# A change to a kernel

A Trainium2 kernel in raw Bass. Each change is traced through the code before it is run; then its result is given, and at the end why.

## The inputs

From the reference program:

~~~python
D_MODEL = 2048
BATCH = 1
SEQ = 256
DEPTH = 2
DEC_BATCH = 8
DEC_SEQ = 4
PAST_LEN = 2048
PAGE_SIZE = 128
MIX_WIDTH = D_MODEL
SWA_WIDTH = MIX_WIDTH // 2
RET_WIDTH = MIX_WIDTH - SWA_WIDTH
SWA_HEADS = 8
SWA_KV_HEADS = 2
SWA_HEAD_DIM = SWA_WIDTH // SWA_HEADS
WINDOW = 128
BLOCK = WINDOW
RET_HEADS = 4
RET_KEY_DIM = RET_WIDTH // RET_HEADS
RET_VAL_DIM = RET_WIDTH // RET_HEADS
RET_CHUNK = 128
ROPE_BASE = 10000.0
N_BUCKETS = 32
MAX_DISTANCE = 128
EPS = 1e-6
_FF_RAW = -(-8 * D_MODEL // 3)
D_FF = -(-_FF_RAW // 256) * 256
_SEG = (SWA_HEADS * SWA_HEAD_DIM, SWA_KV_HEADS * SWA_HEAD_DIM, SWA_KV_HEADS * SWA_HEAD_DIM,
        RET_HEADS * RET_KEY_DIM, RET_HEADS * RET_KEY_DIM, RET_HEADS * RET_VAL_DIM, RET_WIDTH)
IN_COLS = sum(_SEG)
SPLITS = tuple(int(s) for s in np.cumsum(_SEG)[:-1])
kernel_name = "hymba_swa_sink_retention_decode_step"
_drawn_inputs = setup_inputs
def setup_inputs(seed: int = 0) -> dict:
    key = jax.random.key(seed)
    ks = jax.random.split(key, 16)
    f32 = jnp.float32
    kv_shape = (DEPTH, DEC_BATCH, WINDOW, SWA_KV_HEADS, SWA_HEAD_DIM)
    return {
        "x_prompt": jax.random.normal(ks[0], (BATCH, SEQ, D_MODEL), f32),
        "x_sample": jax.random.normal(ks[1], (DEC_BATCH, DEC_SEQ, D_MODEL), f32),
        "cache_k_win": jax.random.normal(ks[2], kv_shape, f32),
        "cache_v_win": jax.random.normal(ks[3], kv_shape, f32),
        "state_ret": 0.5 * jax.random.normal(ks[4], (DEPTH, DEC_BATCH, RET_HEADS, RET_KEY_DIM, RET_VAL_DIM), f32),
        "rel_bias": 0.5 * jax.random.normal(ks[5], (N_BUCKETS, SWA_HEADS), f32),
        "w_in": jax.random.normal(ks[6], (DEPTH, D_MODEL, IN_COLS), f32) * D_MODEL ** -0.5,
        "sinks": 0.5 * jax.random.normal(ks[7], (DEPTH, SWA_HEADS), f32),
        "w_o": jax.random.normal(ks[8], (DEPTH, MIX_WIDTH, D_MODEL), f32) * MIX_WIDTH ** -0.5,
        "norm_mix": 1.0 + 0.05 * jax.random.normal(ks[9], (DEPTH, D_MODEL), f32),
        "norm_ffn": 1.0 + 0.05 * jax.random.normal(ks[10], (DEPTH, D_MODEL), f32),
        "w_gate_up": jax.random.normal(ks[11], (DEPTH, D_MODEL, 2 * D_FF), f32) * D_MODEL ** -0.5,
        "w_down": jax.random.normal(ks[12], (DEPTH, D_FF, D_MODEL), f32) * D_FF ** -0.5,
        "norm_final": 1.0 + 0.05 * jax.random.normal(ks[13], (D_MODEL,), f32),
    }
def setup_inputs(seed=0):
    import zlib
    import numpy as np
    out = dict(_drawn_inputs(seed))
    spreads = {}
    factors = {'sinks': 6.715}
    for name, (base, spread) in spreads.items():
        noise = np.random.default_rng([zlib.crc32(name.encode()), seed]).standard_normal(out[name].shape)
        drawn = base * np.exp(spread * noise) if base else spread * noise
        out[name] = __import__('jax').numpy.asarray(drawn.astype(out[name].dtype))
    for name, factor in factors.items():
        out[name] = (out[name] * factor).astype(out[name].dtype)
    return out
~~~

## The kernel

This version passes the check below. Parts that the changes do not touch are left out, as marked.

~~~python
from contextlib import ExitStack
import concourse.bass as bass
from concourse import mybir
F32 = mybir.dt.float32
F32R = mybir.dt.float32r
ACT = mybir.ActivationFunctionType
ALU = mybir.AluOpType
AX = mybir.AxisListType
P = 128
D_MODEL = 2048
DEPTH = 2
NP = 256
DB = 8
DT = 4
NS = DB * DT
T = NP + NS
KT = D_MODEL // P
D_FF = 5632
FT = D_FF // P
HEADS = 8
KV = 2
WIN = 128
RH = 4
EPS = 1e-6
SCALE = float(P) ** -0.5
KSCALE = float(256) ** -0.5
PAIR = 2 * P
IN_K, IN_V, IN_QR, IN_KR, IN_VR, IN_GR = 1024, 1280, 1536, 2560, 3584, 4608
COPIES = P // NS
R_IN, R_O, R_FFN, R_DOWN = 0, 22, 30, 74
ROUNDS = 98
P_IN, P_O, P_FFN, P_DOWN = 0, 22, 30, 74
PAIRS_PER_ACC = 41
FULL = (4, 4, 4, 4)
DOWN_ROUNDS = (FULL, FULL, (4, 4, 2, 2))
CREDIT = 2
X_PIECES = ((0, 2), (2, 4), (4, 8), (8, 12), (12, 16))
LEAD = 3
GLEAD = 6
OWN = 4
XLEN = 3 * P
TABLES = {}
# ... lines 43 to 48 left out
TABLE_COLS = _at
FIRST_COLS = TABLES["cos"][0]
BANK_USES = {
# ... lines 52 to 59 left out
BANK_OF = {n: b for uses in BANK_USES.values() for n, b in uses}
def _count(part, bank):
    return sum(1 for _, b in BANK_USES[part] if b == bank)
def use_number(name, layer, group=0):
    bank = BANK_OF[name]
    part = next(k for k, uses in BANK_USES.items() if name in dict(uses))
    names = [n for n, b in BANK_USES[part] if b == bank]
    pre, grp, post = (_count(k, bank) for k in ("pre", "group", "post"))
    at = layer * (pre + RH * grp + post) + names.index(name)
    if part == "group":
        return at + group * grp + pre
    if part == "post":
        return at + pre + RH * grp
    return at
def hybrid_trunk(nc, xT, cache_kT, cache_k, cache_v, state, rel_bias, w_in, sinks, sinksT, w_o, gainsT, w_gate_up,
                 w_down, tables, onehot, yT, new_kp, new_vp, new_rp, new_ks, new_vs, new_rs):
    bias_line = nc.dram_tensor("bias_line", (HEADS, XLEN), F32)
    bias_rows = nc.dram_tensor("bias_rows", (HEADS, P, XLEN), F32)
    with ExitStack() as ctx:
        def sb(name, shape, dt=F32):
            return ctx.enter_context(nc.sbuf_tensor(name, shape, dt))
        def sem(name):
            return ctx.enter_context(nc.semaphore(name))
        x_res = sb("x_res", [P, KT, T])
        xg_hi = sb("xg_hi", [P, KT, T], F32R)
        xg_lo = sb("xg_lo", [P, KT, T], F32R)
# ... lines 86 to 89 left out
        gains = sb("gains", [P, 2 * DEPTH + 1, KT])
# ... lines 91 to 95 left out
        pair_tmp = sb("pair_tmp", [P, 2, T])
# ... lines 97 to 103 left out
        scratch0 = nc.sbuf_base
        hid_hi = sb("hid_hi", [P, FT - KT, T], F32R)
        hid_lo = sb("hid_lo", [P, FT - KT, T], F32R)
        scratch_end = nc.sbuf_base
        at = [scratch0]
        def over(name, shape, dt=F32):
            size = 4
            for n in shape[1:]:
                size *= n
            t = nc.alloc_sbuf_tensor_at(name, shape, dt, offset=at[0])
            at[0] += (size + 31) // 32 * 32
            assert at[0] <= scratch_end, (name, at[0] - scratch_end)
            return t
        qT = over("qT", [P, HEADS, T])
        biasT = over("biasT", [P, 2, NP])
        kcT = over("kcT", [P, 4, P])
        vc = over("vc", [P, 2, PAIR])
        state_o = nc.alloc_sbuf_tensor_at("state_o", [P, PAIR], F32, offset=at[0])
        samp_o = nc.alloc_sbuf_tensor_at("samp_o", [P, P], F32, offset=at[0])
        samp_p = over("samp_p", [P, P + NS])
        samp_pT = over("samp_pT", [P, P])
# ... lines 125 to 129 left out
        rot_tmp = over("rot_tmp", [P, 2, T])
        k_copies = nc.alloc_sbuf_tensor_at("k_copies", [P, 2, P], F32, offset=at[0])
        v_copies = nc.alloc_sbuf_tensor_at("v_copies", [P, 2, P], F32, offset=at[0] + 2 * P * 4)
        gate = over("gate", [P, 2, T])
        kr_tok = over("kr_tok", [P, 2, PAIR])
        vr_tok = over("vr_tok", [P, 2, PAIR])
        k_stack = over("k_stack", [P, PAIR], F32R)
        v_stack = over("v_stack", [P, PAIR], F32R)
        pT = nc.alloc_sbuf_tensor_at("pT", [P, NP + P], F32, offset=at[0])
        ret_sT = over("ret_sT", [P, NP + P + NS])
        cos_std = over("cos_std", [P, T])
        sin_std = over("sin_std", [P, T])
        k_own = nc.alloc_sbuf_tensor_at("k_own", [P, OWN, PAIR], F32R, offset=at[0])
        q_head = over("q_head", [P, 2, NP])
        at[0] += (OWN * PAIR - 2 * NP) * 4
        q_own = nc.alloc_sbuf_tensor_at("q_own", [P, 2, DB * (NS + DT)], F32, offset=at[0])
        probs = [over(f"probs{h}", [P, NP + P]) for h in range(2)]
        stats = over("stats", [P, 24])
        setup_squares = nc.alloc_sbuf_tensor_at("setup_squares", [P, KT, T], F32, offset=scratch0)
        setup_xg = nc.alloc_sbuf_tensor_at("setup_xg", [P, KT // 2, T], F32, offset=scratch0 + KT * T * 4)
        setup_hot = nc.alloc_sbuf_tensor_at("setup_hot", [33, XLEN + HEADS + DEPTH], F32, offset=at[0])
        setup_rows = nc.alloc_sbuf_tensor_at("setup_rows", [HEADS, XLEN + DEPTH], F32, offset=at[0] + 2048)
        st = over("st", [P, 2 * DB, PAIR])
        ps = ctx.enter_context(nc.psum_tensor("ps", [P, 8, 512], F32))
        acc = [ps[:, 0:2, 0:T], ps[:, 2:4, 0:T]]
        def bank(name, cols, parts=P, c0=0, p0=0):
            return ps[p0:p0 + parts, BANK_OF[name], c0:c0 + cols]
        def table(name, parts=P):
            a, b = TABLES[name]
            return cst[0:parts, a:b]
        def samp_heads(kv):
            rows = bank("samp_oT", 64, P, 64 * kv).rearrange("p (x n) -> p x n", n=16)
            return rows[:, 0:4:3, :].rearrange("p b (h t) -> p b h t", h=4)
        ident, ones, eps, cos, sin = (table(n) for n in ("ident", "ones", "eps", "cos", "sin"))
        def over_pair(ap):
            return ap.unsqueeze(1).to_broadcast([P, 2, ap.shape[1]])
        setup_consts = sem("setup_consts")
        consts_loaded = sem("consts_loaded")
        gains_loaded = sem("gains_loaded")
        x_loaded = [sem(f"x_loaded{i}") for i in range(len(X_PIECES))]
        raw_loaded = [sem(f"raw_loaded{s}") for s in range(4)]
        hi_ready = [sem(f"hi_ready{q}") for q in range(4)]
# ... lines 172 to 176 left out
        x_new = sem("x_new")
        xg_hi_ready = sem("xg_hi_ready")
        sq_ready = sem("sq_ready")
        sq_added = sem("sq_added")
        xg_ready = sem("xg_ready")
        qkv_ready = sem("qkv_ready")
        q_staged = sem("q_staged")
# ... lines 184 to 219 left out
        ffn_silu = sem("ffn_silu")
# ... lines 221 to 235 left out
        def multiplied(e, r):
            e.wait_ge(ring_used[3], 2 * r + 3)
        def filled(e, name, layer, group=0):
            e.wait_ge(bank_filled[BANK_OF[name]], use_number(name, layer, group) + 1)
        def free(e, name, layer, group=0):
            e.wait_ge(bank_read[BANK_OF[name]], use_number(name, layer, group) + 1)
        def copied(e, name, layer, group=0):
            e.wait_ge(bank_read[BANK_OF[name]], use_number(name, layer, group) + 2)
        def steady(e):
            e.sem_inc(waited, 1)
        block = ctx.enter_context(nc.Block())
        def load_x(e, i):
            a, b = X_PIECES[i]
            e.dma_start(x_res[:, a:b, :], xT[:, a:b, :]).then_inc(x_loaded[i], 16)
        def piece_of(pair):
            return next(i for i, (a, b) in enumerate(X_PIECES) if a <= 2 * pair < b)
        @block.sync
        def _(sp):
            load_x(sp, 0)
            def load_round(r, w, layer, n, kt0=0, sizes=FULL, chunks=4):
                kt = kt0
                for s in range(chunks):
                    j = 2 * s + 1
                    sp.wait_ge(split_ready[j % 4], 2 * r + j // 4 + 1)
                    block, t = kt // 4, kt % 4
                    src = w[bass.ds(layer, 1), bass.ds(n, 1), block:block + 1, :, t:t + sizes[s], :]
                    sp.dma_start(raw[s][:, 0:sizes[s], :],
                                 src.rearrange("l n b p t c -> p (l n b t) c")).then_inc(raw_loaded[s], 16)
                    kt += sizes[s]
            with sp.Fori(0, DEPTH) as layer:
                r0 = layer * ROUNDS
                for n, col in enumerate((IN_K, IN_V)):
                    load_round(r0 + n, w_in, layer, col // PAIR)
                with sp.Fori(0, 4) as i:
                    load_round(r0 + 2 + i, w_in, layer, i)
                with sp.Fori(0, RH) as g:
                    for n, col in enumerate((IN_QR, IN_KR, IN_VR, IN_GR)):
                        load_round(r0 + 6 + g * 4 + n, w_in, layer, g + col // PAIR)
                with sp.Fori(0, 8) as i:
                    load_round(r0 + R_O + i, w_o, layer, i)
                with sp.Fori(0, FT // 2) as i:
                    load_round(r0 + R_FFN + i * 2, w_gate_up, layer, i)
                    load_round(r0 + R_FFN + i * 2 + 1, w_gate_up, layer, i + FT // 2)
                with sp.Fori(0, 8) as i:
                    for n, sizes in enumerate(DOWN_ROUNDS):
                        load_round(r0 + R_DOWN + i * 3 + n, w_down, layer, i, 16 * n, sizes)
        @block.scalar
        def _(act):
            def split(r, j0, j1, sizes=FULL):
                for j in range(j0, j1):
                    s, q, n = j // 2, j % 4, sizes[j // 2] // 2
                    act.wait_ge(raw_loaded[s], r * 16 + 16)
                    act.wait_ge(ring_used[q], 2 * r + j // 4 + 1)
                    nc.scalar.activation(w_hi[q][:, 0:n, :], raw[s][:, n * (j % 2):n * (j % 2) + n, :],
                                         ACT.Copy).then_inc(hi_ready[q], 1)
            def split_on(r, lead=LEAD, next_lead=None):
                split(r, lead, 8)
                split(r + 1, 0, next_lead or lead)
            def pair_hi(t, norm):
                steady(act)
                for c in range(2):
                    ins = nc.scalar.activation(xg_hi[:, bass.ds(t + c, 1), :], x_res[:, bass.ds(t + c, 1), :],
                                               ACT.Copy, scale=gains[:, norm, bass.ds(t + c, 1)])
                ins.then_inc(xg_hi_ready, 1)
            def pair_squares(t, n):
                act.wait_ge(sq_added, n + 1)
                steady(act)
                nc.scalar.activation(pair_tmp[:], x_res[:, bass.ds(t, 2), :], ACT.Square).then_inc(sq_ready, 1)
            def residual_pair(t, norm, n):
                pair_hi(t, norm)
                pair_squares(t, n)
            def rms(name, layer):
                filled(act, name, layer)
                nc.scalar.activation(rstd[:], bank(name, T), ACT.Sqrt, bias=eps,
                                     scale=1.0 / D_MODEL).then_inc(bank_read[BANK_OF[name]], 1)
            def copy_out(dst, name, cols, parts=P, c0=0, done=True):
                ins = nc.scalar.activation(dst, bank(name, cols, parts, c0), ACT.Copy)
                if done:
                    ins.then_inc(bank_read[BANK_OF[name]], 1)
                return ins
            nc.scalar.preload_act_table(ACT.Square)
            act.dma_start(gains[:], gainsT).then_inc(gains_loaded, 16)
            load_x(act, 1)
            load_x(act, 2)
            act.dma_start(cst[:, 0:FIRST_COLS], tables[:, 0:FIRST_COLS]).then_inc(setup_consts, 16)
            load_x(act, 3)
            load_x(act, 4)
            act.dma_start(cst[:, FIRST_COLS:], tables[:, FIRST_COLS:]).then_inc(consts_loaded, 16)
            act.wait_ge(gains_loaded, 16)
            def first_pair(j):
                act.wait_ge(x_loaded[piece_of(j)], 16)
                if j % 2 == 0:
                    pair_hi(2 * j, 0)
                    return
                own = setup_xg[:, j - 1:j + 1, :]
                for c in range(2):
                    nc.scalar.activation(setup_xg[:, j - 1 + c, :], x_res[:, 2 * j + c, :], ACT.Copy,
                                         scale=gains[:, 0, 2 * j + c:2 * j + c + 1])
                act.drain()
                nc.scalar.activation(xg_hi[:, 2 * j:2 * j + 2, :], own, ACT.Copy).then_inc(xg_hi_ready, 1)
            def first_squares(i):
                part = slice(4 * i, 4 * i + 4)
                nc.scalar.activation(setup_squares[:, part, :], x_res[:, part, :], ACT.Square).then_inc(sq_ready, 2)
            for j in range(8):
                first_pair(j)
                split(0, j, j + 1)
            split(1, 0, 2)
            first_squares(0)
            split(1, 2, 4)
            first_squares(1)
            split(1, 4, 5)
            first_squares(2)
            split(1, 5, 6)
            first_squares(3)
            act.wait_ge(setup_filled, 1)
            nc.scalar.activation(setup_rows[:, 0:XLEN], ps[0:HEADS, 4, 0:XLEN], ACT.Copy).then_inc(bank_read[4], 1)
            nc.scalar.activation(sink_s[:], ps[:, 5, 0:DEPTH], ACT.Copy).then_inc(bank_read[5], 1)
            act.drain().then_inc(rows_ready, 1)
            for layer in range(DEPTH):
                r0 = layer * ROUNDS
# ... lines 356 to 376 left out
                split(r0 + 5, 0, 8)
                split(r0 + 6, 0, GLEAD)
                with act.Fori(0, RH) as g:
                    done = layer * RH + g
                    r = r0 + 6 + g * 4
                    act.wait_ge(qkv_ready, layer * 6 + 6)
                    steady(act)
                    for h in range(2):
                        nc.scalar.activation(q_head[:, h:h + 1, :], qT[:, bass.ds(g + 4 * h, 1), 0:NP], ACT.Copy)
                    for h in range(2):
                        src = qT[:, 4 * h:4 * h + 4, bass.ds(g * 2 * DT + NP, 2 * DT)]
                        ins = nc.scalar.activation(
                            samp_q[:, 32 * h:32 * h + 32].rearrange("p (b h t) -> p b h t", b=2, h=4),
                            src.rearrange("p h (b t) -> p b h t", b=2), ACT.Copy)
                    ins.then_inc(q_staged, 1)
                    split(r, GLEAD, 8)
                    split(r + 1, 0, 1)
                    def exponentials(h):
                        act.wait_ge(negmax_ready, done * 2 + h + 1)
                        s = stats[:, 12 * h:12 * h + 12]
                        nc.scalar.activation(probs[h][:, 0:P], probs[h][:, 0:P], ACT.Exp, bias=s[:, 2:3],
                                             accum_out=s[:, 4:5])
                        nc.scalar.activation(probs[h][:, P:P + NP], probs[h][:, P:P + NP], ACT.Exp,
                                             bias=s[:, 3:4], accum_out=s[:, 5:6])
                        nc.scalar.activation(s[:, 6:8], s[:, 2:4], ACT.Exp,
                                             bias=s[:, 10:11]).then_inc(exp_ready, 1)
                    def normalise(h):
                        act.wait_ge(sum_inverted, done * 2 + h + 1)
                        s = stats[:, 12 * h:12 * h + 12]
                        nc.scalar.activation(probs[h][:, 0:P], probs[h][:, 0:P], ACT.Copy, scale=s[:, 0:1])
                        nc.scalar.activation(probs[h][:, P:P + NP], probs[h][:, P:P + NP], ACT.Copy,
                                             scale=s[:, 1:2]).then_inc(probs_ready, 1)
                    exponentials(0)
                    split(r + 1, 1, 4)
                    normalise(0)
                    exponentials(1)
                    split(r + 1, 4, 6)
                    normalise(1)
                    filled(act, "pT0", layer, g)
                    copy_out(pT[:], "pT0", NP + P)
                    split(r + 1, 6, 7)
                    act.wait_ge(samp_negmax, done + 1)
                    nc.scalar.activation(samp_p[:], samp_p[:], ACT.Exp, bias=stats[:, 21:22],
                                         accum_out=stats[:, 22:23])
                    nc.scalar.activation(stats[:, 23:24], stats[:, 21:22], ACT.Exp,
                                         bias=sink_s[:, bass.ds(layer, 1)]).then_inc(samp_exp, 1)
                    split(r + 1, 7, 8)
                    split(r + 2, 0, 2)
                    def head_hi(h):
                        filled(act, f"pv{h}", layer, g)
                        steady(act)
                        copy_out(cat_hi[:, bass.ds(g + 4 * h, 1), 0:NP], f"pv{h}", NP,
                                 done=False).then_inc(cat_hi_ready, 1)
# ... lines 430 to 444 left out
                    for h in range(2):
                        ins = nc.scalar.activation(
                            cat_hi[:, 4 * h:4 * h + 4, bass.ds(g * 2 * DT + NP, 2 * DT)].rearrange(
                                "p h (b t) -> p b h t", b=2), samp_heads(h), ACT.Copy)
                    ins.then_inc(cat_hi_ready, 1)
                    filled(act, "state_q", layer, g)
# ... lines 451 to 461 left out
                    nc.scalar.activation(k_stack[:], bank("kr_copies", PAIR), ACT.Copy,
                                         scale=table("kdecay_s")[:, bass.ds(g, 1)]).then_inc(k_hi_ready, 1)
                    split(r + 3, 3, 5)
                    filled(act, "vr_tok", layer, g)
                    copy_out(vr_tok[:], "vr_tok", 512)
                    filled(act, "vr_copies", layer, g)
                    nc.scalar.activation(v_stack[:], bank("vr_copies", PAIR), ACT.Copy).then_inc(v_hi_ready, 1)
                    split(r + 3, 5, 7)
                    def own_keys(b0, b1):
                        for b in range(b0, b1):
                            if b >= OWN:
                                filled(act, f"st{b - OWN}", layer, g)
                            nc.scalar.activation(k_own[:, b % OWN, :], k_stack[:].bitcast(F32), ACT.Copy,
                                                 scale=table("own_rows")[:, b:b + 1]).then_inc(own_ready, 1)
                    act.wait_ge(k_stacked, done + 1)
                    own_keys(0, OWN)
# ... lines 478 to 493 left out
                    nc.scalar.activation(rot_tmp[:, 0, :], bank("gnorm", T), ACT.Sqrt, bias=eps,
                                         scale=1.0 / PAIR).then_inc(bank_read[BANK_OF["gnorm"]], 1)
                    act.wait_ge(gate_raw, done + 1)
                    nc.scalar.activation(gate[:], gate[:], ACT.Silu).then_inc(gate_ready, 1)
                    split(r + 4, 4, GLEAD)
                    act.wait_ge(mixed_ready, done + 1)
                    steady(act)
                    nc.scalar.activation(cat_hi[:, bass.ds(g * 2 + HEADS, 2), :], vr[:],
                                         ACT.Copy).then_inc(cat_hi_ready, 1)
                split(r0 + R_O, GLEAD, GLEAD + 1)
                with act.Fori(0, 4) as i:
                    for c in range(2):
                        split_on(r0 + R_O + i * 2 + c, GLEAD + 1)
                        n = layer * 16 + i * 2 + c
                        act.wait_ge(x_new, n + 1)
                        pair_squares(i * 4 + 2 * c, n + 8)
                        pair_hi(i * 4 + 2 * c, layer * 2 + 1)
                split_on(r0 + R_FFN, GLEAD + 1, GLEAD)
                rms("rms_ffn", layer)
                act.wait_ge(mixer_left, layer + 1)
                steady(act)
                nc.scalar.preload_act_table(ACT.Silu)
                def gate_up(i, t_hi, first=False):
                    r = r0 + R_FFN + i * 2
                    n = layer * (FT // 2) + i
                    if not first:
                        split_on(r)
                        split(r + 1, LEAD, 4)
                    act.wait_ge(ffn_gate, n + 1)
                    nc.scalar.activation(pair_tmp[:], pair_tmp[:], ACT.Silu).then_inc(ffn_silu, 1)
                    split(r + 1, GLEAD if first else 4, 8)
                    split(r + 2, 0, LEAD)
                    act.wait_ge(hid_ready32, n + 1)
                    steady(act)
                    nc.scalar.activation(t_hi, pair_tmp[:], ACT.Copy).then_inc(hid_hi_ready, 1)
                gate_up(0, cat_hi[:, 0:2, :], first=True)
                with act.Fori(1, KT // 2) as i:
                    gate_up(i, cat_hi[:, bass.ds(i * 2, 2), :])
                with act.Fori(0, (FT - KT) // 2) as i:
                    gate_up(i + KT // 2, hid_hi[:, bass.ds(i * 2, 2), :])
                split(r0 + R_DOWN, LEAD, LEAD + 1)
                last = layer == DEPTH - 1
                def down_pair(i, c, ends=False):
                    r = r0 + R_DOWN + i * 6 + 3 * c
                    t = i * 4 + 2 * c
                    split(r, LEAD + 1, 8)
                    split(r + 1, 0, 8)
                    split(r + 2, 0, 8, DOWN_ROUNDS[2])
                    if not ends:
                        split(r + 3, 0, LEAD + 1)
                    n = layer * 16 + 8 + i * 2 + c
                    if ends:
                        act.wait_ge(sq_added, n + 8 + 1)
                        for k in range(2):
                            act.wait_ge(x_new, n + 1 + k)
                            nc.scalar.activation(pair_tmp[:, k, :], x_res[:, t + k, :],
                                                 ACT.Square).then_inc(sq_ready, 1)
                    else:
                        act.wait_ge(x_new, n + 1)
                        pair_squares(t, n + 8)
                    if last:
                        act.drain()
                        for k in range(2):
                            ins = nc.scalar.activation(x_res[:, bass.ds(t + k, 1), :], x_res[:, bass.ds(t + k, 1), :],
                                                       ACT.Copy, scale=gains[:, 2 * DEPTH, bass.ds(t + k, 1)])
                        ins.then_inc(xg_hi_ready, 1)
                    else:
                        pair_hi(t, layer * 2 + 2)
                if last:
                    nc.scalar.preload_act_table(ACT.Sqrt)
                with act.Fori(0, 3 if last else 4) as i:
                    for c in range(2):
                        down_pair(i, c)
# ... lines 567 to 570 left out
            for i in range(4):
                act.wait_ge(y_ready, i + 1)
                act.dma_start(yT.rearrange("(t p) n -> p t n", p=P)[:, 4 * i:4 * i + 4, :],
                              x_res[:, 4 * i:4 * i + 4, :]).then_inc(out_stored, 16)
            act.wait_ge(out_stored, 64)
        @block.vector
        def _(dve):
            def split(r, j0, j1, sizes=FULL):
                for j in range(j0, j1):
                    s, q, n = j // 2, j % 4, sizes[j // 2] // 2
                    dve.wait_ge(hi_ready[q], 2 * r + j // 4 + 1)
                    nc.vector.tensor_tensor(w_lo[q][:, 0:n, :], raw[s][:, n * (j % 2):n * (j % 2) + n, :],
                                            w_hi[q][:, 0:n, :].bitcast(F32),
                                            ALU.subtract).then_inc(split_ready[q], 1)
            def split_on(r, lead=LEAD, next_lead=None):
                split(r, lead, 8)
                split(r + 1, 0, next_lead or lead)
            def lo_of_pair(t, norm, n):
                dve.wait_ge(xg_hi_ready, n + 1)
                for c in range(2):
                    ins = nc.vector.scalar_tensor_tensor(
                        xg_lo[:, bass.ds(t + c, 1), :], x_res[:, bass.ds(t + c, 1), :],
                        gains[:, norm, bass.ds(t + c, 1)],
                        xg_hi[:, bass.ds(t + c, 1), :].bitcast(F32), ALU.mult, ALU.subtract)
                ins.then_inc(xg_ready, 1)
            def reciprocal_std(name, layer):
                copied(dve, name, layer)
                nc.vector.reciprocal(rstd[:], rstd[:])
                dve.drain()
            for q in range(4):
                dve.sem_inc(split_ready[q], CREDIT)
            for a in range(2):
                dve.sem_inc(acc_read[a], 1)
            for b in (6, 7):
                dve.sem_inc(bank_read[b], 1)
            dve.sem_inc(group_used, 1)
            nc.vector.memset(setup_hot[32:33, XLEN:XLEN + HEADS], 1.0).then_inc(setup_done, 1)
            dve.wait_ge(gains_loaded, 16)
            for j in range(8):
                if j % 2 == 0:
                    lo_of_pair(2 * j, 0, j)
                else:
                    dve.wait_ge(xg_hi_ready, j + 1)
                    nc.vector.tensor_tensor(xg_lo[:, 2 * j:2 * j + 2, :], setup_xg[:, j - 1:j + 1, :],
                                            xg_hi[:, 2 * j:2 * j + 2, :].bitcast(F32),
                                            ALU.subtract).then_inc(xg_ready, 1)
                split(0, j, j + 1)
            def add_setup_squares(a, b, n):
                dve.drain()
                nc.vector.tensor_tensor(setup_squares[:, a:a + n, :], setup_squares[:, a:a + n, :],
                                        setup_squares[:, b:b + n, :], ALU.add)
            dve.wait_ge(consts_loaded, 16)
            for layer in range(DEPTH):
                r0 = layer * ROUNDS
                def evacuate(dst, a, r):
                    multiplied(dve, r)
                    return nc.vector.tensor_tensor(dst, acc[a], over_pair(rstd[:]), ALU.mult)
                if layer > 0:
                    split(r0, LEAD + 1, 8)
                split(r0 + 1, 0, 3)
                multiplied(dve, r0)
# ... lines 632 to 641 left out
                if layer == 0:
# ... lines 643 to 645 left out
                    nc.vector.tensor_tensor(sq_acc[:], setup_squares[:, 0, :], setup_squares[:, 1, :],
                                            ALU.add).then_inc(sq_added, KT // 2)
                split(r0 + 1, 7, 8)
                split(r0 + 2, 0, 4)
# ... lines 650 to 657 left out
                for n in range(4):
                    split_on(r0 + 2 + n, 6 if n == 0 else LEAD, LEAD)
                    evacuate(qT[:, 2 * n:2 * n + 2, :], n % 2, r0 + 2 + n).then_inc(acc_read[n % 2], 1)
                    dve.drain().then_inc(qkv_ready, 1)
                split(r0 + 6, LEAD, GLEAD)
                with dve.Fori(0, RH) as g:
                    done = layer * RH + g
                    r = r0 + 6 + g * 4
                    def scores(h):
                        filled(dve, f"s{h}", layer, g)
                        if h == 0:
                            dve.wait_ge(group_loaded, done * 48 + 48)
                        s = stats[:, 12 * h:12 * h + 12]
                        nc.vector.tensor_copy(s[:, 10:11], sink_p[:, bass.ds(layer, 1), bass.ds(g + 4 * h, 1)])
                        nc.vector.scalar_tensor_tensor(probs[h][:, 0:P], bank(f"s{h}", P), SCALE,
                                                       biasT[:, h, P:NP], ALU.mult, ALU.add)
                        nc.vector.scalar_tensor_tensor(probs[h][:, P:P + NP], bank(f"s{h}", NP, P, P), SCALE,
                                                       biasT[:, h, :], ALU.mult,
                                                       ALU.add).then_inc(bank_read[BANK_OF[f"s{h}"]], 1)
                        dve.drain()
                        nc.vector.tensor_reduce(s[:, 0:1], probs[h][:, 0:P], AX.X, ALU.max)
                        nc.vector.tensor_reduce(s[:, 1:2], probs[h][:, P:P + NP], AX.X, ALU.max)
                        dve.drain()
                        nc.vector.tensor_scalar(s[:, 2:4], s[:, 0:2], s[:, 10:11], -1.0, ALU.max,
                                                ALU.mult).then_inc(negmax_ready, 1)
                    def invert_sum(h):
                        dve.wait_ge(exp_ready, done * 2 + h + 1)
                        s = stats[:, 12 * h:12 * h + 12]
                        nc.vector.tensor_tensor(s[:, 8:10], s[:, 4:6], s[:, 6:8], ALU.add)
                        dve.drain()
                        nc.vector.reciprocal(s[:, 0:2], s[:, 8:10]).then_inc(sum_inverted, 1)
                    def rotate(x, a, r, scale, r_split):
                        multiplied(dve, r)
                        nc.vector.scalar_tensor_tensor(rot_tmp[:], acc[a], scale, over_pair(cos_std[:]), ALU.mult,
                                                       ALU.mult)
                        nc.vector.scalar_tensor_tensor(pair_tmp[:], acc[a], scale, over_pair(sin_std[:]), ALU.mult,
                                                       ALU.mult).then_inc(acc_read[a], 1)
                        split(r_split, 3, 4)
                        dve.drain()
                        nc.vector.tensor_tensor(x[:, 0, :], rot_tmp[:, 0, :], pair_tmp[:, 1, :], ALU.subtract)
                        nc.vector.tensor_tensor(x[:, 1, :], pair_tmp[:, 0, :], rot_tmp[:, 1, :], ALU.add)
                    def head_lo(h):
                        dve.wait_ge(cat_hi_ready, done * 4 + h + 1)
                        nc.vector.tensor_tensor(cat_lo[:, bass.ds(g + 4 * h, 1), 0:NP], bank(f"pv{h}", NP).unsqueeze(1),
                                                cat_hi[:, bass.ds(g + 4 * h, 1), 0:NP].bitcast(F32),
                                                ALU.subtract).then_inc(bank_read[BANK_OF[f"pv{h}"]], 1)
                    split(r, GLEAD, 7)
                    scores(0)
                    split(r, 7, 8)
                    split(r + 1, 0, 2)
                    scores(1)
                    split(r + 1, 2, 3)
                    invert_sum(0)
                    rotate(q_rot, 0, r, 1.0, r + 1)
                    split(r + 1, 4, 5)
                    invert_sum(1)
                    split(r + 1, 5, 6)
                    filled(dve, "samp_s", layer, g)
                    nc.vector.scalar_tensor_tensor(samp_p[:, 0:P], bank("samp_s", P), SCALE, bias_s[:, 0:P],
                                                   ALU.mult, ALU.add)
                    nc.vector.scalar_tensor_tensor(samp_p[:, P:P + NS], bank("samp_s", NS, P, P), SCALE,
                                                   table("own")[:, bass.ds(g * NS, NS)], ALU.mult,
                                                   ALU.add).then_inc(bank_read[BANK_OF["samp_s"]], 1)
                    dve.drain()
# ... lines 722 to 747 left out
                    def copies(dst, src):
                        return nc.vector.tensor_copy(
                            dst[:].rearrange("p v (c n) -> p v c n", c=COPIES),
                            src[:, :, NP:T].unsqueeze(2).to_broadcast([P, 2, COPIES, NS]))
# ... lines 752 to 792 left out
                    nc.vector.tensor_tensor(v_stack[2 * NS:P, :], bank("vr_copies", PAIR, 2 * NS, 0, 2 * NS),
                                            v_stack[2 * NS:P, :].bitcast(F32),
                                            ALU.subtract).then_inc(bank_read[BANK_OF["vr_copies"]], 1)
                    dve.drain().then_inc(v_stacked, 1)
                    split(r + 3, 5, 7)
                    dve.wait_ge(state_loaded, done * 32 + 32)
                    def update_states(b0, b1):
                        for b in range(b0, b1):
                            filled(dve, f"st{b}", layer, g)
                            s = st[:, 2 * b:2 * b + 2, :]
                            ins = nc.vector.scalar_tensor_tensor(
                                s, s, table("gammaC")[:, bass.ds(g, 1)],
                                bank(f"st{b}", 512).rearrange("p (k n) -> p k n", k=2), ALU.mult,
                                ALU.add)
                            ins.then_inc(bank_read[BANK_OF[f"st{b}"]], 1)
# ... lines 808 to 829 left out
                    nc.vector.tensor_tensor(vr[:], vr[:], gate[:], ALU.mult).then_inc(mixed_ready, 1)
                    split(r + 4, 5, GLEAD)
                    dve.wait_ge(cat_hi_ready, done * 4 + 4)
                    nc.vector.tensor_tensor(cat_lo[:, bass.ds(g * 2 + HEADS, 2), :], vr[:],
                                            cat_hi[:, bass.ds(g * 2 + HEADS, 2), :].bitcast(F32),
                                            ALU.subtract).then_inc(cat_ready, 1)
                def add_last_to_residual(a, r, t):
                    multiplied(dve, r)
                    for k in range(2):
                        nc.vector.tensor_tensor(x_res[:, t + k, :], acc[a][:, k, :], x_res[:, t + k, :], ALU.add)
                        dve.drain().then_inc(x_new, 1)
                def add_to_residual(a, r, i, c):
                    multiplied(dve, r)
                    xs = x_res[:, bass.ds(i * 4 + 2 * c, 2), :]
                    nc.vector.tensor_tensor(xs, acc[a], xs, ALU.add).then_inc(acc_read[a], 1)
                    dve.drain().then_inc(x_new, 1)
                split(r0 + R_O, GLEAD, GLEAD + 1)
                with dve.Fori(0, 4) as i:
                    for c in range(2):
                        split_on(r0 + R_O + i * 2 + c, GLEAD + 1, GLEAD)
                        add_to_residual(c, r0 + R_O + i * 2 + c, i, c)
                        split(r0 + R_O + i * 2 + c + 1, GLEAD, GLEAD + 1)
                        lo_of_pair(i * 4 + 2 * c, layer * 2 + 1, layer * 16 + i * 2 + c + 8)
                split_on(r0 + R_FFN, GLEAD + 1, GLEAD)
                reciprocal_std("rms_ffn", layer)
                def gate_up(i, t_hi, t_lo, first=False):
                    r = r0 + R_FFN + i * 2
                    n = layer * (FT // 2) + i
                    if not first:
                        split_on(r)
                    evacuate(pair_tmp[:], 0, r).then_inc(acc_read[0], 1)
                    dve.drain().then_inc(ffn_gate, 1)
                    split(r + 1, GLEAD if first else 3, 6)
                    dve.wait_ge(ffn_silu, n + 1)
                    nc.vector.tensor_tensor(pair_tmp[:], pair_tmp[:], over_pair(rstd[:]), ALU.mult)
                    split(r + 1, 6, 8)
                    split(r + 2, 0, 3)
                    multiplied(dve, r + 1)
                    nc.vector.tensor_tensor(pair_tmp[:], acc[1], pair_tmp[:], ALU.mult).then_inc(acc_read[1], 1)
                    dve.drain().then_inc(hid_ready32, 1)
                    dve.wait_ge(hid_hi_ready, n + 1)
                    nc.vector.tensor_tensor(t_lo, pair_tmp[:], t_hi.bitcast(F32), ALU.subtract).then_inc(hid_ready, 1)
                gate_up(0, cat_hi[:, 0:2, :], cat_lo[:, 0:2, :], first=True)
                with dve.Fori(1, KT // 2) as i:
                    gate_up(i, cat_hi[:, bass.ds(i * 2, 2), :], cat_lo[:, bass.ds(i * 2, 2), :])
                with dve.Fori(0, (FT - KT) // 2) as i:
                    gate_up(i + KT // 2, hid_hi[:, bass.ds(i * 2, 2), :], hid_lo[:, bass.ds(i * 2, 2), :])
                split(r0 + R_DOWN, LEAD, LEAD + 1)
                last = layer == DEPTH - 1
                def down_pair(i, c, ends=False):
                    r = r0 + R_DOWN + i * 6 + 3 * c
# ... lines 881 to 883 left out
                    if ends:
                        add_last_to_residual(c, r + 2, i * 4 + 2 * c)
                        return
                    split(r + 3, 0, LEAD)
                    add_to_residual(c, r + 2, i, c)
                    split(r + 3, LEAD, LEAD + 1)
                    if not last:
                        lo_of_pair(i * 4 + 2 * c, layer * 2 + 2, layer * 16 + 8 + i * 2 + c + 8)
                with dve.Fori(0, 3 if last else 4) as i:
                    for c in range(2):
                        down_pair(i, c)
# ... lines 895 to 897 left out
            reciprocal_std("rms_mix", DEPTH)
            dve.wait_ge(xg_hi_ready, DEPTH * 16 + 8)
            for i in range(4):
                y = x_res[:, 4 * i:4 * i + 4, :]
                nc.vector.tensor_tensor(y, y, rstd[:].unsqueeze(1).to_broadcast([P, 4, T]),
                                        ALU.mult).then_inc(y_ready, 1)
        @block.tensor
        def _(pe):
            def products(r, a, x_hi, x_lo, kt0=0, kt_x=0, j0=0, j1=8, sizes=FULL, kts=KT, ready=None):
                for j in range(j0, j1):
                    s, q, n = j // 2, j % 4, sizes[j // 2] // 2
# ... lines 909 to 926 left out
            def acc_free(a, layer, pair):
                pe.wait_ge(acc_read[a], layer * PAIRS_PER_ACC + pair + 1)
            def sum_partitions(name, layer, parts, group=0):
                free(pe, name, layer, group)
                for n, x in enumerate(parts):
                    ins = nc.tensor.matmul(bank(name, T), ones, x, start=(n == 0), stop=(n == len(parts) - 1))
                ins.then_inc(bank_filled[BANK_OF[name]], 1)
# ... lines 934 to 936 left out
            for layer in range(DEPTH):
                r0 = layer * ROUNDS
                def in_pair(r, a, n, j0=0, j1=8, first=False):
                    def ready(k0, size):
                        pe.wait_ge(xg_ready, layer * 16 + (k0 + size) // 2)
                    if j0 == 0:
                        acc_free(a, layer, n)
                    products(r, a, xg_hi, xg_lo, j0=j0, j1=j1, ready=ready if first else None)
# ... lines 945 to 983 left out
                    def fill(name):
                        free(pe, name, layer, g)
                    def is_filled(ins, name):
                        ins.then_inc(bank_filled[BANK_OF[name]], 1)
                    def scores(h):
                        fill(f"s{h}")
                        nc.tensor.matmul(bank(f"s{h}", P), q_head[:, h, 0:P], kT[:, h, 0:P], start=True, stop=True)
                        is_filled(nc.tensor.matmul(bank(f"s{h}", NP, P, P), q_head[:, h, P:NP], kT[:, h, 0:NP],
                                                   start=True, stop=True), f"s{h}")
                    def transpose_probs(h):
                        pe.wait_ge(probs_ready, done * 2 + h + 1)
                        fill(f"pT{h}")
                        for b in range(3):
                            ins = nc.tensor.transpose(bank(f"pT{h}", P, P, P * b), probs[h][:, P * b:P * b + P], ident)
                        is_filled(ins, f"pT{h}")
                    def values(h):
                        copied(pe, f"pT{h}", layer, g)
                        fill(f"pv{h}")
                        v = [v_tok[:, b, P * h:P * h + P] for b in range(2)]
                        nc.tensor.matmul(bank(f"pv{h}", P), v[0], pT[:, 0:P], start=True, stop=True)
                        nc.tensor.matmul(bank(f"pv{h}", P, P, P), v[0], pT[:, P:NP], start=True, stop=False)
                        is_filled(nc.tensor.matmul(bank(f"pv{h}", P, P, P), v[1], pT[:, NP:NP + P], start=False,
                                                   stop=True), f"pv{h}")
# ... lines 1007 to 1119 left out
                    def keys_times_values(b0, b1):
                        for b in range(b0, b1):
                            pe.wait_ge(own_ready, done * DB + b + 1)
                            fill(f"st{b}")
                            for d in range(2):
                                ins = nc.tensor.matmul(bank(f"st{b}", PAIR, P, PAIR * d),
                                                       k_own[:, b % OWN, P * d:P * d + P], v_stack[:], start=True,
                                                       stop=True)
                            is_filled(ins, f"st{b}")
# ... lines 1129 to 1142 left out
                def cat_wait(k0, size):
                    if k0 + size == KT:
                        pe.wait_ge(cat_ready, layer * RH + RH)
# ... lines 1146 to 1153 left out
                def ffn_ready(k0, size):
                    pe.wait_ge(xg_ready, layer * 16 + 8 + (k0 + size) // 2)
                acc_free(0, layer, P_FFN // 2)
                products(r0 + R_FFN, 0, xg_hi, xg_lo, ready=ffn_ready)
# ... lines 1158 to 1166 left out
                def hid_wait(k0, size):
                    pe.wait_ge(hid_ready, layer * (FT // 2) + (k0 + size + 1) // 2)
# ... lines 1169 to 1186 left out
            def add_squares(n):
                pool.wait_ge(sq_ready, n + 1)
                nc.gpsimd.tensor_tensor(sq_acc[:], sq_acc[:], pair_tmp[:, 0, :], ALU.add)
                pool.drain()
                nc.gpsimd.tensor_tensor(sq_acc[:], sq_acc[:], pair_tmp[:, 1, :], ALU.add)
                pool.drain().then_inc(sq_added, 1)
# ... lines 1193 to 1207 left out
            def shifted(head, col, dims):
                return bass.AP(bias_rows, head * (P * XLEN) + (P - 1 + col), dims)
# ... lines 1210 to 1240 left out
                def load_group(g):
                    pool.wait_ge(group_used, layer * RH + g + 1)
                    steady(pool)
                    pool.dma_start(biasT[:], shifted(g, 0, [[XLEN - 1, P], [4 * P * XLEN, 2], [1, NP]])
                                   ).then_inc(group_loaded, 16)
                    pool.dma_start(kcT[:], cache_kT[bass.ds(layer, 1), bass.ds(g, 1)].rearrange(
                        "l g d b k w -> d (l g b k) w")).then_inc(group_loaded, 16)
                    pool.dma_start(vc[:], cache_v[bass.ds(layer, 1), bass.ds(g * 2, 2)].rearrange(
                        "l b w k d -> w (l b) (k d)")).then_inc(group_loaded, 16)
                def move_states(g, last=False):
                    done = layer * RH + g
                    def head_rows(states, k):
                        return states[bass.ds(layer, 1), :, bass.ds(g, 1), P * k:P * k + P, :].rearrange(
                            "l b r p v -> p (l b r) v")
# ... lines 1255 to 1297 left out
def shape_tables():
# ... lines 1299 to 1301 left out
    def put(name, value, parts=P):
        a, b = TABLES[name]
        cst[0:parts, a:b] = np.asarray(value, np.float64).reshape(-1, b - a) if np.ndim(value) else value
# ... lines 1305 to 1312 left out
    pos = np.concatenate([np.arange(NP), np.tile(2048 + np.arange(DT), DB)]).astype(f)
# ... lines 1314 to 1347 left out
def blocked(w):
    import numpy as np
    depth, rows, cols = w.shape
    return np.asarray(w).reshape(depth, rows // 512, 4, P, cols // PAIR, PAIR).transpose(0, 4, 1, 3, 2, 5)
def kernel(x_prompt, x_sample, cache_k_win, cache_v_win, state_ret, rel_bias, w_in, sinks, w_o, norm_mix,
# ... lines 1353 to 1358 left out
    gains = np.stack([g for l in range(DEPTH) for g in (np.asarray(norm_mix)[l], np.asarray(norm_ffn)[l])]
                     + [np.asarray(norm_final)])
# ... lines 1361 to 1374 left out
    aps = [nc.dram_tensor(k, v.shape, mybir.dt.from_np(v.dtype), kind="ExternalInput").ap() for k, v in ins.items()]
    aps += [nc.dram_tensor(k, shape, F32, kind="ExternalOutput").ap() for k, shape in outs.items()]
# ... lines 1377 to 1382 left out
~~~

## The check

Each version is built for the chip and then run in the instruction-level simulator with its race detector on. The run must end, and the outputs must be finite and agree with the reference within bounds. A version can fail by a data race, a semaphore race, a deadlock, NaN or inf, wrong values, a read of memory that it has not written, or a refusal by the build. The simulator fills memory that was never written with NaN and refuses most reads of bytes that still belong to an earlier tile.

## Change 1, to the kernel above

~~~diff
--- before.py
+++ after.py
@@ -146,7 +146,6 @@
         probs = [over(f"probs{h}", [P, NP + P]) for h in range(2)]
         stats = over("stats", [P, 24])
         setup_squares = nc.alloc_sbuf_tensor_at("setup_squares", [P, KT, T], F32, offset=scratch0)
-        setup_xg = nc.alloc_sbuf_tensor_at("setup_xg", [P, KT // 2, T], F32, offset=scratch0 + KT * T * 4)
         setup_hot = nc.alloc_sbuf_tensor_at("setup_hot", [33, XLEN + HEADS + DEPTH], F32, offset=at[0])
         setup_rows = nc.alloc_sbuf_tensor_at("setup_rows", [HEADS, XLEN + DEPTH], F32, offset=at[0] + 2048)
         st = over("st", [P, 2 * DB, PAIR])
@@ -251,7 +250,6 @@
             return next(i for i, (a, b) in enumerate(X_PIECES) if a <= 2 * pair < b)
         @block.sync
         def _(sp):
-            load_x(sp, 0)
             def load_round(r, w, layer, n, kt0=0, sizes=FULL, chunks=4):
                 kt = kt0
                 for s in range(chunks):
@@ -315,6 +313,7 @@
                 return ins
             nc.scalar.preload_act_table(ACT.Square)
             act.dma_start(gains[:], gainsT).then_inc(gains_loaded, 16)
+            load_x(act, 0)
             load_x(act, 1)
             load_x(act, 2)
             act.dma_start(cst[:, 0:FIRST_COLS], tables[:, 0:FIRST_COLS]).then_inc(setup_consts, 16)
@@ -322,22 +321,12 @@
             load_x(act, 4)
             act.dma_start(cst[:, FIRST_COLS:], tables[:, FIRST_COLS:]).then_inc(consts_loaded, 16)
             act.wait_ge(gains_loaded, 16)
-            def first_pair(j):
-                act.wait_ge(x_loaded[piece_of(j)], 16)
-                if j % 2 == 0:
-                    pair_hi(2 * j, 0)
-                    return
-                own = setup_xg[:, j - 1:j + 1, :]
-                for c in range(2):
-                    nc.scalar.activation(setup_xg[:, j - 1 + c, :], x_res[:, 2 * j + c, :], ACT.Copy,
-                                         scale=gains[:, 0, 2 * j + c:2 * j + c + 1])
-                act.drain()
-                nc.scalar.activation(xg_hi[:, 2 * j:2 * j + 2, :], own, ACT.Copy).then_inc(xg_hi_ready, 1)
             def first_squares(i):
                 part = slice(4 * i, 4 * i + 4)
                 nc.scalar.activation(setup_squares[:, part, :], x_res[:, part, :], ACT.Square).then_inc(sq_ready, 2)
             for j in range(8):
-                first_pair(j)
+                act.wait_ge(x_loaded[piece_of(j)], 16)
+                pair_hi(2 * j, 0)
                 split(0, j, j + 1)
             split(1, 0, 2)
             first_squares(0)
@@ -390,7 +379,7 @@
                             src.rearrange("p h (b t) -> p b h t", b=2), ACT.Copy)
                     ins.then_inc(q_staged, 1)
                     split(r, GLEAD, 8)
-                    split(r + 1, 0, 1)
+                    split(r + 1, 0, 2)
                     def exponentials(h):
                         act.wait_ge(negmax_ready, done * 2 + h + 1)
                         s = stats[:, 12 * h:12 * h + 12]
@@ -407,7 +396,7 @@
                         nc.scalar.activation(probs[h][:, P:P + NP], probs[h][:, P:P + NP], ACT.Copy,
                                              scale=s[:, 1:2]).then_inc(probs_ready, 1)
                     exponentials(0)
-                    split(r + 1, 1, 4)
+                    split(r + 1, 2, 4)
                     normalise(0)
                     exponentials(1)
                     split(r + 1, 4, 6)
@@ -519,9 +508,12 @@
                     if not first:
                         split_on(r)
                         split(r + 1, LEAD, 4)
+                    else:
+                        split(r + 1, GLEAD, 8)
                     act.wait_ge(ffn_gate, n + 1)
                     nc.scalar.activation(pair_tmp[:], pair_tmp[:], ACT.Silu).then_inc(ffn_silu, 1)
-                    split(r + 1, GLEAD if first else 4, 8)
+                    if not first:
+                        split(r + 1, 4, 8)
                     split(r + 2, 0, LEAD)
                     act.wait_ge(hid_ready32, n + 1)
                     steady(act)
@@ -607,13 +599,7 @@
             nc.vector.memset(setup_hot[32:33, XLEN:XLEN + HEADS], 1.0).then_inc(setup_done, 1)
             dve.wait_ge(gains_loaded, 16)
             for j in range(8):
-                if j % 2 == 0:
-                    lo_of_pair(2 * j, 0, j)
-                else:
-                    dve.wait_ge(xg_hi_ready, j + 1)
-                    nc.vector.tensor_tensor(xg_lo[:, 2 * j:2 * j + 2, :], setup_xg[:, j - 1:j + 1, :],
-                                            xg_hi[:, 2 * j:2 * j + 2, :].bitcast(F32),
-                                            ALU.subtract).then_inc(xg_ready, 1)
+                lo_of_pair(2 * j, 0, j)
                 split(0, j, j + 1)
             def add_setup_squares(a, b, n):
                 dve.drain()
@@ -701,9 +687,8 @@
                         nc.vector.tensor_tensor(cat_lo[:, bass.ds(g + 4 * h, 1), 0:NP], bank(f"pv{h}", NP).unsqueeze(1),
                                                 cat_hi[:, bass.ds(g + 4 * h, 1), 0:NP].bitcast(F32),
                                                 ALU.subtract).then_inc(bank_read[BANK_OF[f"pv{h}"]], 1)
-                    split(r, GLEAD, 7)
+                    split(r, GLEAD, 8)
                     scores(0)
-                    split(r, 7, 8)
                     split(r + 1, 0, 2)
                     scores(1)
                     split(r + 1, 2, 3)
@@ -859,10 +844,13 @@
                         split_on(r)
                     evacuate(pair_tmp[:], 0, r).then_inc(acc_read[0], 1)
                     dve.drain().then_inc(ffn_gate, 1)
-                    split(r + 1, GLEAD if first else 3, 6)
+                    split(r + 1, GLEAD if first else 3, 8 if first else 6)
                     dve.wait_ge(ffn_silu, n + 1)
                     nc.vector.tensor_tensor(pair_tmp[:], pair_tmp[:], over_pair(rstd[:]), ALU.mult)
-                    split(r + 1, 6, 8)
+                    if first:
+                        dve.drain()
+                    else:
+                        split(r + 1, 6, 8)
                     split(r + 2, 0, 3)
                     multiplied(dve, r + 1)
                     nc.vector.tensor_tensor(pair_tmp[:], acc[1], pair_tmp[:], ALU.mult).then_inc(acc_read[1], 1)
~~~

### Trace

1. Inventory of the diff.
 - Hunk 1 drops `setup_xg`, a static overlay at `scratch0 + KT*T*4`.
 - Hunks 2 and 3 move `load_x(·, 0)` from sync to scalar, using `x_loaded[0]`.
 - Hunk 4 deletes `first_pair`; every j now runs `pair_hi(2*j, 0)`, which touches `xg_hi`, `xg_hi_ready` and `waited`.
 - Hunks 5 and 6 move scalar's split of piece 1 of round r+1 in front of `exponentials(0)`.
 - Hunk 7 makes the first `gate_up` on scalar split pieces 6..7 of r+1 before `ffn_gate`.
 - Hunk 8 makes vector use `lo_of_pair` for every j in setup.
 - Hunk 9 puts vector piece 7 of round r before `scores(0)`.
 - Hunk 10 makes the first `gate_up` on vector split 6..7 before `ffn_silu`, with a drain after the multiply.

2. Removing `setup_xg`. The printed uses were in `first_pair` and in vector's odd-j branch, and both are gone. It was an overlay, so no other offset moves: `setup_squares`, `setup_hot` and `st` take theirs from `scratch0` and `at[0]`. Uses inside left-out lines cannot be seen.

3. Who loads `x_res[:, 0:2, :]` now? Scalar issues `load_x(act, 0)` after the gains load, with `.then_inc(x_loaded[0], 16)`. Scalar may start DMAs; it already starts pieces 1 to 4. `act.wait_ge(x_loaded[piece_of(j)], 16)` still precedes each pair: j=0 waits piece 0, j=1 piece 1, j=2 and 3 piece 2, j=7 piece 4. Each semaphore counts one DMA, so 16 means all of it has landed, as the Trainium skill's DMA page requires. Sync's first instruction is now a wait on `split_ready[1] >= 1`, met by vector's `sem_inc(split_ready[q], CREDIT)`.

4. Does vector read `x_res` safely for odd j? `lo_of_pair(2*j, 0, j)` waits `xg_hi_ready >= j + 1`, and that increment follows scalar's wait on the x piece. For j=1 the wait is 2, met by the second pair's second activation; for j=7 it is 8. `pair_hi` increments once per pair, as the deleted path did, so the total is still 8. Vector's own `wait_ge(gains_loaded, 16)` remains and covers the gains operand. `xg_ready` rises once per j in both forms. The value is x·gain minus the rounded high part, the same arithmetic. The deleted `act.drain()` ordered only the write and read of `setup_xg`; the new path reads nothing scalar just wrote.

5. `pair_hi` also calls `steady(act)`, four more increments of `waited`. Does some wait count them? No printed line waits on `waited`, and the pool also increments it, in `load_group`. The printed lines show no exact count.

6. Split coverage in the group on scalar: 6..7 of r, then 0..1, 2..3, 4..5, 6, 7 of r+1, each once. Vector: 6..7 of r, 0..1, 2, then 3 in `rotate`, 4, 5 as printed. Nothing is missed or doubled.

7. Can scalar's earlier piece 1 deadlock? It waits `raw_loaded[0] >= (r+1)*16+16` and `ring_used[1] >= 2(r+1)+1 = 2r+3`. The load needs vector's piece 1 of round r, done before the group by GLEAD=6. The ring value needs the tensor engine to have finished piece 5 of round r, whose low part vector also split before the group. The left-out tensor lines decide where piece 5 stands. Something is still known about it. In the earlier order vector's `split(r + 1, 0, 2)`, ahead of `scores(1)`, already needed scalar's piece 1 and so tensor piece 5, and scalar's pieces 1..3 preceded `normalise(0)`. So tensor pieces 5 to 7 must stand before `transpose_probs(0)`, and piece 5 before anything that depends on vector's `scores(1)`. What may stand ahead of piece 5 is `scores(0)` and perhaps `scores(1)`, which ask for `q_staged` and for bank reads that do not come from exponentials. Scalar has passed `q_staged`, so the printed dependencies form no cycle.

8. Can vector's piece 7 before `scores(0)` deadlock? It waits `hi_ready[3] >= 2r+2`, from scalar's `split(r, GLEAD, 8)`, which is before scalar's first wait on vector's scores. Scalar's piece 7 needs `ring_used[3] >= 2r+2`, tensor piece 3 of round r. Piece 2 was already needed before `scores(0)` through piece 6. Could tensor piece 3 stand behind something waiting for vector's scores of head 0? Only if the left-out order places such an item, say a `scores(1)` reusing the same bank, between pieces 2 and 3. That order is not printed, so this point stays a small open risk. Early groups have the same counts: layer 0, g=0, r=6 asks for 14 on `ring_used[3]`; g=3, r=18 asks for 38.

9. Data hazards near `scores(0)`. With the split between gone, its last instruction writes `s[:, 2:4]` and `split(r + 1, 0, 2)` follows on unrelated buffers. `scores(1)` uses the other twelve columns of `stats`. Inside `scores`, both `dve.drain()` calls remain. On scalar, `normalise(0)` still waits `sum_inverted`, which follows `exp_ready`, so the in-place Exp results have completed before being scaled.

10. First `gate_up` on scalar, layer 0, r=30. `split_on(r0 + R_FFN, GLEAD + 1, GLEAD)` has covered r piece 7 and r+1 pieces 0..5; the new branch covers 6..7, and `if not first` prevents a repeat. Pieces 6 and 7 need tensor pieces 2 and 3 of r+1. Vector's low parts 0..5 of r+1 are split before `reciprocal_std`, so tensor can reach them without `ffn_gate`. Raw chunk 3 of r+1 needs vector's piece 7 of round r, split there too. Even if the left-out order puts the `rms_ffn` sum ahead of pieces 2 and 3, `rms` on scalar has already consumed that sum by then. Scalar therefore arrives at `ffn_gate`, which vector signals after evacuating acc 0 of round r. No circle forms.

11. First `gate_up` on vector. After `ffn_gate`, `split(r + 1, 6, 8)` waits for scalar's pieces 6..7, which no longer sit behind anything vector has yet to do. Then `ffn_silu` comes from scalar. The following multiply writes `pair_tmp`, and the later multiply by `acc[1]` reads it. The Trainium skill's vector page warns that a same-engine read after write is not safe by itself; the added `dve.drain()` stands between them, and the splits of r+2 as well.
 Those splits: scalar's `split(r + 2, 0, LEAD)` piece 2 needs tensor piece 6 of r+1, whose low half vector has finished by then. In later trips vector takes 3..5, then 6..7 after `ffn_silu`, with scalar's 3, then 4..7 unchanged in order.

12. Weighing. Every semaphore keeps its totals apart from `waited`, which no printed line waits on. Every moved read keeps its writer's increment ahead of it. The riskiest new access is vector's piece 7 before `scores(0)`; `split(r, GLEAD, 8)` ahead of `exponentials` on scalar closes it, subject to the unprinted tensor order. The forecast is that the version passes, with a hang as the remaining alternative.

Verdict before the run: it passes the check (chance of passing: 88 in 100).

### Result

The version passed the check. It also gave the right result on a Trainium2 chip.

## Why change 1 passed

A near version failed with a data race:

~~~text
RaceCondition: Single-core race (core 0)
READ(pair_tmp) without proper synchronization with prior op WRITE(pair_tmp) which is DVE instruction #567, but this READ is only synchronized with DVE instructions through #566.
Prior Instruction I-4135 : DVE TensorTensor wait:S[ffn_silu]>=1 out=[dt.float32@pair_tmp_set:[[576, 128], [1, 576]]] in=[dt.float32@pair_tmp_set:[[576, 128], [1, 576]], dt.float32@rstd_set:[[288, 128], [0, 2], [1, 288]]] op=AluOpType.mult 
[cut]
~~~

From that version to this one:

~~~diff
--- before.py
+++ after.py
@@ -848,5 +848,7 @@
                     dve.wait_ge(ffn_silu, n + 1)
                     nc.vector.tensor_tensor(pair_tmp[:], pair_tmp[:], over_pair(rstd[:]), ALU.mult)
-                    if not first:
+                    if first:
+                        dve.drain()
+                    else:
                         split(r + 1, 6, 8)
                     split(r + 2, 0, 3)
~~~

The weakest place is the first `gate_up` on vector. There `split(r + 1, GLEAD if first else 3, 8 if first else 6)` puts pieces 6 and 7 before the multiply that writes `pair_tmp`. The later `acc[1]` multiply reads `pair_tmp`.

In the kernel before the change `split(r + 1, 6, 8)` came after the write. `multiplied(dve, r + 1)` waits for a count of `ring_used[3]` that is reached only after the tensor engine uses piece 7. That piece's vector increment followed the write, so the wait covered it. Now the chain ends at a piece 7 issued before the write, and `dve.drain()` under `if first` supplies the missing order. Other trips keep the old chain.

The near version lacks only that drain. Its message names `I-4135`, waiting `S[ffn_silu]>=1`, as DVE #567, and says the read is synchronized only through #566, likely the piece 7 subtract. The reader is cut off; it is likely the `acc[1]` multiply.

The rule, from the message, is that a vector read needs a wait or drain covering the earlier vector write. The vector page also warns of stale reads, but it measured one intervening vector instruction removing them. The near version has three splits of r+2 in between and the checker still refuses it; no run of it on a chip is shown.

The trace in hindsight. The forecast was right. Step 11 decided it: it found the write and read of `pair_tmp` and closed them with the added `dve.drain()`. Its further closing reason is false: "and the splits of r+2 as well". Those three splits stood in the near version too and it raced, because `multiplied(dve, r + 1)` reaches back only to piece 7 of r+1, now issued before the write. Step 12 therefore named the wrong place as riskiest. It took vector's piece 7 before `scores(0)`, while the near run shows it was the `pair_tmp` read.

Steps 7 and 8 rested on the left-out tensor order; the pass settles that neither moved split hangs. Step 5's doubt about `waited` is settled likewise.

To carry over. When a split is moved ahead of a same-engine write, check whether a later wait ordered that write only through the split's increment; if so, a drain or another wait must cover the write before its read.
